# A change to a kernel

A Trainium2 kernel in Tile. Each change is traced through the code before it is run; then its result is given, and at the end why.

## The inputs

From the reference program:

~~~python
D_MODEL = 1024
BATCH = 1
SEQ = 512
DEPTH = 2
DEC_BATCH = 8
DEC_SEQ = 4
PAST_LEN = 2048
PAGE_SIZE = 128
HEAD_DIM = 64
D_MIX = D_MODEL
RET_HEADS = 6
MOBA_HEADS = 6
POOL_GROUPS = 4
RET_W = RET_HEADS * HEAD_DIM
MOBA_W = MOBA_HEADS * HEAD_DIM
POOL_W = D_MIX - RET_W - MOBA_W
POOL_GC = POOL_W // POOL_GROUPS
POOL_WINDOWS = (2, 4, 8, 16)
POOL_BUF = 15
RET_CHUNK = 128
MOBA_BLOCK = 256
MOBA_TOPK = 3
MOBA_QBLK = 32
ROPE_THETA = 10000.0
EPS = 1e-6
D_IN = 4 * RET_W + 4 * MOBA_W + 2 * POOL_W
kernel_name = "hybrid_retention_moba_pool_decode_step"
F32 = jnp.float32
_drawn_inputs = setup_inputs
def setup_inputs(seed: int = 0) -> dict:
    key = jax.random.key(seed)
    ks = jax.random.split(key, 16)
    n_pages = PAST_LEN // PAGE_SIZE
    n_pool = (DEC_BATCH * n_pages * 5) // 4
    page_table = jax.random.permutation(ks[0], n_pool)[:DEC_BATCH * n_pages].reshape(DEC_BATCH, n_pages).astype(jnp.int32)
    nrm = jax.random.normal
    return {
        "x_prompt": nrm(ks[1], (BATCH, SEQ, D_MODEL), F32),
        "x_sample": nrm(ks[2], (DEC_BATCH, DEC_SEQ, D_MODEL), F32),
        "cache_k": nrm(ks[3], (DEPTH, n_pool, PAGE_SIZE, MOBA_HEADS, HEAD_DIM), F32),
        "cache_v": nrm(ks[4], (DEPTH, n_pool, PAGE_SIZE, MOBA_HEADS, HEAD_DIM), F32),
        "state_ret": nrm(ks[5], (DEPTH, DEC_BATCH, RET_HEADS, HEAD_DIM, HEAD_DIM), F32),
        "state_pool": nrm(ks[6], (DEPTH, DEC_BATCH, POOL_BUF, POOL_W), F32),
        "page_table": page_table,
        "norm_w": 1.0 + 0.02 * nrm(ks[7], (DEPTH, D_MODEL), F32),
        "w_in": nrm(ks[8], (DEPTH, D_MODEL, D_IN), F32) * D_MODEL ** -0.5,
        "w_out": nrm(ks[9], (DEPTH, D_MIX, D_MODEL), F32) * D_MIX ** -0.5,
        "ret_gn_w": 1.0 + 0.02 * nrm(ks[10], (DEPTH, RET_W), F32),
        "q_norm_w": 1.0 + 0.02 * nrm(ks[11], (DEPTH, HEAD_DIM), F32),
        "k_norm_w": 1.0 + 0.02 * nrm(ks[12], (DEPTH, HEAD_DIM), F32),
        "pool_w": nrm(ks[13], (DEPTH, POOL_GROUPS, POOL_GC, POOL_GC), F32) * POOL_GC ** -0.5,
        "pool_b": 0.02 * nrm(ks[14], (DEPTH, POOL_GROUPS, POOL_GC), F32),
        "pool_scale": 1.0 + 0.1 * nrm(ks[15], (DEPTH, POOL_W), F32),
    }
def setup_inputs(seed=0):
    import zlib
    import numpy as np
    out = dict(_drawn_inputs(seed))
    spreads = {}
    factors = {'ret_gn_w': 5.795, 'q_norm_w': 8.0, 'k_norm_w': 8.465, 'pool_b': 7.42}
    for name, (base, spread) in spreads.items():
        noise = np.random.default_rng([zlib.crc32(name.encode()), seed]).standard_normal(out[name].shape)
        drawn = base * np.exp(spread * noise) if base else spread * noise
        out[name] = __import__('jax').numpy.asarray(drawn.astype(out[name].dtype))
    for name, factor in factors.items():
        out[name] = (out[name] * factor).astype(out[name].dtype)
    return out
~~~

## The kernel

This version passes the check below. Parts that the changes do not touch are left out, as marked.

~~~python
import math
from contextlib import ExitStack
import numpy as np
import concourse.bass as bass
import concourse.tile as tile
from concourse import mybir
from concourse._compat import with_exitstack
F32 = mybir.dt.float32
F32R = mybir.dt.float32r
I32 = mybir.dt.int32
AF = mybir.ActivationFunctionType
OP = mybir.AluOpType
AX = mybir.AxisListType.X
PSUM = bass.MemoryType.PSUM
D = 1024
SEQ = 512
NS = 32
NTOK = SEQ + NS
NB = 8
NQ = 4
H = 6
HD = 64
PAST = 2048
PAGES = 16
PAGE = 128
BLOCKS = 8
EPS = 1e-6
BIG = 1e30
PBUF = 15
UW = PBUF + SEQ + NB * (PBUF + NQ)
U0S = PBUF + SEQ
WINDOWS = (2, 4, 8, 16)
COLS = {"rq": (0, 384), "rk": (384, 384), "rv": (768, 384), "rg": (1152, 384),
        "mq": (1536, 384), "mk": (1920, 384), "mv": (2304, 384), "mg": (2688, 384),
        "pu": (3072, 256), "pg": (3328, 256)}
WIDE = ["mq", "mk", "mv", "mg", "rq", "rk", "rv", "rg", "o0", "o1"]
NARROW = ["pu", "pg", "o2"]
TOKENS = ["mq", "mv", "mk", "rq", "rv", "rk", "o0", "o1", "o2"]
OUTC = {"o0": (0, 384), "o1": (384, 384), "o2": (768, 256)}
CST = {}
def _constants():
    parts = []
    def add(name, a):
        a = np.asarray(a, np.float32).reshape(a.shape[0], -1)
        full = np.zeros((128, a.shape[1]), np.float32)
        full[:a.shape[0]] = a
        c0 = sum(p.shape[1] for p in parts)
        CST[name] = (c0, c0 + a.shape[1])
        parts.append(full)
    i128 = np.arange(128)
    add("ident", np.eye(128))
    add("causal", np.where(i128[None, :] <= i128[:, None], 0.0, -BIG))
    add("retmask", (i128[None, :] >= i128[:, None]) * 1.0)
    gam = 1.0 - 2.0 ** (-5.0 - np.arange(H, dtype=np.float64))
    ret_pos = np.zeros((128, 5))
    rope_pos = np.zeros((128, 5), np.float32)
    for t in range(4):
        ret_pos[:, t] = t * 128 + i128
# ... lines 59 to 69 left out
    add("cos", np.concatenate([cos, cos], -1))
    add("sin", np.concatenate([-sin, sin], -1))
    r = i128 % 32
    rj, rh, rq = i128 // 32, r // 4, r % 4
    add("hmask", (rh[:, None] == np.arange(H)[None, :]) * 1.0)
    tok = np.arange(NS)
    own = np.stack([((tok // 4)[None, :] == (4 * g + rj)[:, None]) & ((tok % 4)[None, :] <= rq[:, None])
                    for g in range(2)], 1)
    add("ownadd", np.where(own, 0.0, -BIG))
    add("ownmul", own * 1.0)
    add("bmask", (np.arange(96) % NS // 4)[:, None] == np.arange(NB)[None, :])
    add("lower", np.broadcast_to((np.arange(8)[None, :] < np.arange(8)[:, None])[None] * 1.0, (128, 8, 8)))
    win = np.stack([np.array(WINDOWS)[2 * f + i128 // 64] for f in range(2)], 1)
    add("rcnt", 1.0 / np.minimum(np.arange(16)[None, None, :] + 1, win[:, :, None]))
    add("rwin", 1.0 / win)
    return np.ascontiguousarray(np.concatenate(parts, 1))
_CONST = _constants()
RES = {"acc": 2, "tr": 2, "att": 2, "dec": 1, "pv": 1, "qk": 3, "t1": 2, "t2": 1, "dP": 1,
       "dPT": 1, "P": 2, "PT": 2, "whl": 5, "wraw": 4, "pk": 4, "pv_": 4, "qT": 1, "kT": 1, "kl": 1, "tv": 1, "pt": 1,
       "tabs": 1, "s2": 1, "ks": 1, "kTs": 1, "oPT": 1, "On": 1, "vst": 1, "kst": 1}
SHAPES = {"qk": 384, "t1": 384, "t2": 384, "dP": 256, "dPT": 256, "P": 512, "PT": 512,
          "wraw": 768, "pk": 768, "pv_": 768, "qT": 3072, "kT": 3072, "kl": 1536, "tv": 1536, "pt": 1536, "tabs": 768,
          "s2": UW, "ks": 384, "kTs": 96, "oPT": 128, "On": 512, "vst": 384, "kst": 384}
SP_PRIO = 2
WARM = 1
class _Plan:
    HOP = 0.12
    def __init__(self):
        self.free = {e: 0.0 for e in ("PE", "ACT", "DVE", "POOL", "SP")}
        self.dma_free = 0.0
        self.done = {}
        self.res = {k: [0.0] * n for k, n in RES.items()}
        self.tasks = []
        self.seq = 0
        self.now = 0.0
        self.engine = None
        self.stage = 0
        self.dur = 0.0
        self.late = []
    def spawn(self, gen, prio=5, at=None):
        self.seq += 1
        t = {"gen": gen, "prio": (prio, self.seq), "ready": self.now if at is None else at}
        t["want"] = next(gen)
        self.tasks.append(t)
    def use(self, engine, us):
        assert engine == self.engine, (engine, self.engine)
        self.dur += us
    def flag(self, *key, at=None):
        self.late.append(("flag", key, at))
    def put(self, name, n=1, at=None):
        self.late.append(("put", name, n, at))
    def dma(self, kb, issue=0.6):
        self.dur += issue
        self.dma_free = max(self.dma_free, self.now + issue) + kb / 350.0
        return self.dma_free + 1.9
    def _start(self, t):
        engines, keys, get = t["want"]
        at = t["ready"]
# ... lines 128 to 146 left out
    def run(self):
        while self.tasks:
            best = None
            for t in self.tasks:
                s = self._start(t)
                if s is not None and (best is None or (s[0], t["prio"]) < best[0]):
                    best = ((s[0], t["prio"]), s[1], t)
            assert best is not None, [(t["prio"], t["want"]) for t in self.tasks]
            (self.now, _), self.engine, t = best
            for name in t["want"][2]:
                r = self.res[name]
                r.remove(min(r))
            self.dur, self.late = 0.0, []
            self.stage += 1
            try:
                t["want"] = next(t["gen"])
            except StopIteration:
                self.tasks.remove(t)
            end = self.now + self.dur
            self.free[self.engine] = max(self.free[self.engine], end)
            t["ready"] = end + self.HOP
            for what, *x in self.late:
                if what == "flag":
                    self.done[x[0]] = end + self.HOP if x[1] is None else x[1]
                else:
                    self.res[x[0]] += [end + self.HOP if x[2] is None else x[2]] * x[1]
def R(engines, keys=(), get=()):
    return engines, tuple(keys), tuple(get)
class _Timed:
    def __init__(self, plan, name, eng):
        self.plan, self.name, self.eng, self.last = plan, name, eng, None
    @staticmethod
    def _span(x):
        lo = x.offset % x.ap[0][0]
        return x.tensor.name, lo, lo + sum(st * (n - 1) for st, n in x.ap[1:])
# ... lines 182 to 211 left out
def trunk(ctx, tc, depth, xp, xs, kv, sret, spool, pt, nrow, lpar, w384, w256, cst, y0,
          o_yp, o_ys, o_kp, o_vp, o_ks, o_vs, o_rp, o_rs, o_pp, o_ps):
    nc = tc.nc
    S = nc.sync
    X = _Plan()
    V, A, G = _Timed(X, "DVE", nc.vector), _Timed(X, "ACT", nc.scalar), _Timed(X, "POOL", nc.gpsimd)
    const = ctx.enter_context(tc.tile_pool(name="const", bufs=1))
    work = ctx.enter_context(tc.tile_pool(name="work", bufs=1))
    psum = ctx.enter_context(tc.tile_pool(name="psum", bufs=1, space=PSUM))
    E = mybir.EngineType
    ctx.enter_context(tc.manual_schedule(engines={E.PE, E.Activation, E.DVE, E.Pool}))
    def sb(shape, name, bufs, tag=None, dt=F32):
        return work.tile(shape, dt, name=name, tag=tag or name, bufs=bufs)
    def buf(tag):
        if tag == "whl":
            return sb([128, 2, 768], tag, RES[tag], dt=F32R)
        if tag == "kl":
            return sb([128, SHAPES[tag]], tag, RES[tag], dt=F32R)
        if tag in ("vst", "kst", "oPT"):
            return sb([96, SHAPES[tag]], tag, RES[tag], dt=F32R)
        return sb([128, SHAPES[tag]], tag, RES[tag])
    def ps(tag):
        if tag == "att":
            return psum.tile([128, 2, 512], F32, name=tag, tag=tag, bufs=1)
        return psum.tile([128, 512], F32, name=tag, tag=tag, bufs=RES[tag])
    def mm(out, lhsT, rhs, start=True, stop=True):
        nc.tensor.matmul(out, lhsT, rhs, start=start, stop=stop)
        columns = max(rhs.free_size(), lhsT.free_size()) * (4 if lhsT.dtype == F32 else 1)
        beside = out.offset >= out.ap[0][0]
        X.use("PE", 0.03 if beside else 0.002 + columns * 0.000417)
    def tr(out, in_, n):
        nc.tensor.transpose(out, in_, ident[:n, :n])
        X.use("PE", 0.107 if n > 32 else 0.06)
    def copy(out, in_):
        {"ACT": A.copy, "DVE": V.tensor_copy, "POOL": G.tensor_copy}[X.engine](out, in_)
    def add2(out, in0, in1, op):
        {"POOL": G, "DVE": V}[X.engine].tensor_tensor(out=out, in0=in0, in1=in1, op=op)
    def send(out, in_, kb, keys=(), give=None):
        def g():
            yield R("SP", keys)
            S.dma_start(out, in_)
            at = X.dma(kb)
            if give:
                X.put(give, at=at)
        X.spawn(g(), 3, X.now + X.dur + X.HOP)
    mix = const.tile([128, 8, SEQ], F32, name="mix")
    mixs = const.tile([128, 8, NS], F32, name="mixs")
    def ytile(t, c0=0, W=D):
        return mix[:, c0 // 128:(c0 + W) // 128, t * 128:(t + 1) * 128]
    def col3(x):
        return x.rearrange("p (k c) -> p k c", c=128)
    def heads(x):
        return x.rearrange("p (h e) -> p h e", h=H)
    ctile = const.tile([128, _CONST.shape[1]], F32, name="cst")
    ptt = const.tile([1, NB * PAGES], I32, name="ptt")
    def C(name):
        a, b = CST[name]
        return ctile[:, a:b]
# ... lines 270 to 276 left out
    XT = const.tile([128, 8, 2, NTOK], F32R, name="XT")
    X32 = const.tile([128, 8, NS], F32, name="X32")
    mhalf = const.tile([128, 8], F32, name="mhalf")
    qblk = const.tile([128, 3, NB, 32], F32, name="qblk")
    Sst = [const.tile([128, 3, 128], F32, name=f"Sst{i}") for i in range(2)]
    def rsq(out, x, n, rows, scale, eps=EPS):
        G.tensor_scalar(out, x, scale, eps, op0=OP.mult, op1=OP.add)
        G.tensor_tensor(out=out, in0=out, in1=mhalf[:rows, :n], op=OP.pow)
# ... lines 285 to 287 left out
    def width(n):
        return 384 if n in WIDE else 256
    def slices(n):
        return (3, 2, 1, 0) if n[0] == "o" else (0, 1, 2, 3)
    def raw_tag(ci, s_):
        return "pk" if ci == 0 and s_ > 1 else "wraw"
    def read_raw(ci, s_):
        readers[ci, s_] -= 1
        if not readers[ci, s_]:
            X.put(raw_tag(ci, s_))
    def load_weights():
        for ci, (l, n) in enumerate(chunks):
            W = width(n)
            src = w384[l, WIDE.index(n)] if n in WIDE else w256[l, NARROW.index(n)]
            for s_ in slices(n):
                tag = raw_tag(ci, s_)
                yield R("SP", (), [tag])
                raw = raws[ci, s_] = buf(tag)
                S.dma_start(raw[:, :2 * W], src[s_])
                readers[ci, s_] = 2 if n in TOKENS else 1
                X.flag("raw", ci, s_, at=X.dma(W))
                X.flag("issued", ci, s_)
    def split_weights():
        for ci, (l, n) in enumerate(chunks):
            W2 = 2 * width(n)
            for s_ in slices(n):
# ... lines 314 to 316 left out
                def low(hl=hl, W2=W2, ci=ci, s_=s_):
                    yield R("DVE|POOL")
                    add2(hl[:, 1, :W2], raws[ci, s_][:, :W2], hl[:, 0, :W2].bitcast(F32), OP.subtract)
                    read_raw(ci, s_)
                    X.flag("w", ci, s_)
                X.spawn(low(), 4, X.now + X.dur + X.HOP)
    PASSES = ((0, 0), (1, 0), (0, 1))
    KS_IN = list(range(8))
    KS_OUT = [6, 7, 4, 5, 2, 3, 0, 1]
    def tok_piece(ci, n, t, a, ks, i):
        W = width(n)
        k = ks[i]
        w0, w1 = (wt[ci, k // 2][:, lo, (k % 2) * W:(k % 2 + 1) * W] for lo in range(2))
        for j, (xl, wl) in enumerate(PASSES):
            mm(a[:, :W], XT[:, k, xl, t * 128:(t + 1) * 128], w1 if wl else w0,
               start=i == 0 and j == 0, stop=i == 7 and j == 2)
    def feat_piece(ci, n, f, half, a, ks, i):
        W = width(n)
        k = ks[i]
        n0, n1 = (0, 256) if half == 0 else (256, NTOK)
        c0 = (k % 2) * W + f * 128
        for j, (xl, wl) in enumerate(PASSES):
            mm(a[:, :n1 - n0], wt[ci, k // 2][:, wl, c0:c0 + 128], XT[:, k, xl, n0:n1],
               start=i == 0 and j == 0, stop=i == 7 and j == 2)
    def chunk(ci, outs, ks=KS_IN):
        for oi_, (piece, keys, post) in enumerate(outs):
            for i in range(0, 8, 2):
                s_ = ks[i] // 2
                yield R("PE", [("w", ci, s_)] + ([] if i else list(keys)), [] if i else ["acc"])
                if i == 0:
                    a = ps("acc")
                piece(a, ks, i)
                piece(a, ks, i + 1)
                if oi_ == len(outs) - 1:
                    X.put("whl")
            X.spawn(post(a), 1, X.now + X.dur + X.HOP)
    def sample_piece(ci, n, x, keys, post):
        half = width(n) // 2
        order_ = slices(n)
        yield R("PE", [("raw", ci, s_) for s_ in order_] + list(keys), ["dec"])
        a = ps("dec")
        for s_ in order_:
            for d in range(2):
                for m in range(2):
                    p0 = 64 * d + NS * m
                    mm(a[p0:p0 + NS, :half], x[:, 2 * s_ + d, :], raws[ci, s_][:, (2 * d + m) * half:][:, :half],
                       start=s_ == order_[0], stop=s_ == order_[3])
            read_raw(ci, s_)
        X.spawn(post(a), 1, X.now + X.dur + X.HOP)
    kvt = {}
    def load_pages(part):
        tag = ("pk", "pv_")[part]
        for l in range(depth):
            for g in range(2):
                for n in range(BLOCKS):
                    for j in range(4):
# ... lines 373 to 380 left out
                        for half in range(2):
                            S.dma_start(t_[:, half],
                                        kv[l][bass.ds(pages[2 * j + half], 1), :, part * 384:(part + 1) * 384]
                                        .rearrange("o p f -> (o p) f"))
                            X.flag("kv", l, g, n, j, part, half, at=X.dma(196, 0.56))
    def rmsnorm(l, t, L):
        rows = 128 if t < 4 else NS
        tag = ("qT", "kT", "tv", "tv", "PT")[t]
        st = sb([128, 3], "rst", 4)
        if t == 4:
            yield R("SP", [("ys", l)], ["P", "P"])
            x = [buf("P")[:rows] for _ in range(2)]
            for half in range(2):
                S.dma_start(x[half], (xs if l == 0 else y0[SEQ:, :])[:, half * 512:half * 512 + 512])
                X.flag("xs", l, at=X.dma(64))
            x = [col3(h) for h in x]
            yield R("ACT", [("xs", l)], [tag, tag])
            xn = [buf(tag)[:rows] for _ in range(2)]
            for half in range(2):
                A.activation(col3(xn[half]), x[half], AF.Square, accum_out=st[:rows, half:half + 1])
            yield R("POOL")
            G.tensor_tensor(out=st[:rows, 0:1], in0=st[:rows, 0:1], in1=st[:rows, 1:2], op=OP.add)
        else:
            x = ytile(t)
            first = l == 0 and t == 0
            yield R("ACT", [("y", 0, 0, 0) if first else ("y", l, t)], [tag])
            xn = buf(tag)[:, :D]
            xn3 = col3(xn)
            if first:
                A.activation(xn3[:, 0:4], x[:, 0:4], AF.Square, accum_out=st[:, 0:1])
# ... lines 411 to 414 left out
            else:
                A.activation(xn3, x, AF.Square, accum_out=st[:, 0:1])
                yield R("POOL")
            x, xn = [x[:, 0:4], x[:, 4:8]], [xn[:, 0:512], xn[:, 512:D]]
        rsq(st[:rows, 2:3], st[:rows, 0:1], 1, rows, 1.0 / D)
        c0 = t * 128
        left = [2]
        def turned(half):
            yield R("PE", [("cst0",)], ["tr"])
            p = ps("tr")
            for i in range(4):
                tr(p[:, i * rows:(i + 1) * rows], xn[half][:, i * 128:(i + 1) * 128], rows)
            left[0] -= 1
            if t == 4 or not left[0]:
                X.put(tag)
            pv = p[:, :4 * rows].rearrange("p (k n) -> p k n", k=4)
            ksl = slice(half * 4, half * 4 + 4)
            yield R("ACT")
            A.copy(XT[:, ksl, 0, c0:c0 + rows], pv)
            if t == 4:
                A.copy(X32[:, ksl, :], pv)
            yield R("DVE")
            V.tensor_tensor(out=XT[:, ksl, 1, c0:c0 + rows], in0=pv,
                            in1=XT[:, ksl, 0, c0:c0 + rows].bitcast(F32), op=OP.subtract)
            X.put("tr")
            X.flag("x", l, t, half)
        for half in range(2):
            if half == 0 or t == 0:
                yield R("DVE", [("row", l)])
                row = col3(L["row"][:rows])
            V.scalar_tensor_tensor(col3(xn[half]), x[half], st[:rows, 2:3], row[:, half * 4:half * 4 + 4],
                                   op0=OP.mult, op1=OP.mult)
            if t == 4:
                X.put("P")
            X.spawn(turned(half), 0, X.now + X.dur + X.HOP)
        if t == 4:
            X.flag("normed", l)
    def join_sample(a, out, W):
        half = W // 2
        yield R("ACT", (), ["t2"])
        t_ = buf("t2")
        A.copy(t_[:64, :half], a[64:128, :half])
        yield R("DVE")
        for m in range(2):
            rows = slice(NS * m, NS * m + NS)
            V.tensor_tensor(out=out[:, m * half:(m + 1) * half], in0=a[rows, :half], in1=t_[rows, :half], op=OP.add)
        X.put("t2")
        X.put("dec")
    def projected(a, dst, t, Ct, St, scale=None):
        rows = 128 if t < 4 else NS
        src = a[:, :384]
        if t == 4:
            yield from join_sample(a, dst[:NS], 384)
            src = dst[:NS]
        s3, d3 = heads(src), heads(dst[:rows])
# ... lines 470 to 480 left out
        V.tensor_tensor(out=t1, in0=s3, in1=Ct[:rows][:, None, :].to_broadcast([rows, H, HD]), op=OP.mult)
        sa = St[:rows, 0:32][:, None, :].to_broadcast([rows, H, 32])
        sb_ = St[:rows, 32:64][:, None, :].to_broadcast([rows, H, 32])
        V.tensor_tensor(out=t2[:, :, 0:32], in0=s3[:, :, 32:64], in1=sa, op=OP.mult)
        V.tensor_tensor(out=t2[:, :, 32:64], in0=s3[:, :, 0:32], in1=sb_, op=OP.mult)
# ... lines 486 to 501 left out
        V.tensor_tensor(out=d3, in0=t1, in1=scale[:, :, None].to_broadcast([rows, H, HD]), op=OP.mult)
        X.put("t1")
        X.put("t2")
    def stacked(src, dst, low):
        yield R("ACT")
        for i in range(3):
            if i != low:
                A.copy(dst[NS * i:NS * i + NS], src)
        yield R("DVE")
        V.tensor_tensor(out=dst[NS * low:NS * low + NS], in0=src, in1=dst[:NS].bitcast(F32), op=OP.subtract)
    def to_feat(src, dst, rows, keys=()):
        yield R("PE", keys, ["tr"])
        p = ps("tr")
        for i in range(3):
            tr(p[:, i * rows:(i + 1) * rows], src[:, i * 128:(i + 1) * 128], rows)
        yield R("ACT|DVE")
        copy(dst(), p[:, :3 * rows].rearrange("p (k n) -> p k n", k=3))
        X.put("tr")
    def feat_tile(L, name, tag, src, t):
        if t == 0:
            yield R("PE", (), [tag])
            L[name] = buf(tag)[:, :3 * SEQ].rearrange("p (i n) -> p i n", i=3)
            X.flag(name, id(L))
        yield from to_feat(src, lambda: L[name][:, :, t * 128:(t + 1) * 128], 128, [(name, id(L))])
# ... lines 526 to 535 left out
        p = ps("tr")
# ... lines 537 to 540 left out
        half = slice(0, 64), slice(64, 128)
# ... lines 542 to 555 left out
    def to_blocks(src, dst):
        yield R("PE", (), ["tr"])
        p = ps("tr")
        for i in range(3):
            tr(p[:, i * NS:(i + 1) * NS], src[:, i * 128:(i + 1) * 128], NS)
        yield R("ACT|DVE")
        for i in range(3):
            for h2 in range(2):
                hs = slice(64 * h2, 64 * h2 + 64)
                c0 = (2 * i + h2) * 4
                copy(dst[hs, i, :, c0:c0 + 4], p[hs, i * NS:(i + 1) * NS].rearrange("p (b q) -> p b q", b=NB))
        X.put("tr")
    def head_pick(pv_, out):
        yield R("DVE")
        V.tensor_tensor(out=heads(pv_), in0=heads(pv_), in1=hmb, op=OP.mult)
        V.tensor_reduce(out=out(), in_=pv_.rearrange("p (h e) -> p e h", h=H), axis=AX, op=OP.add)
        X.put("pv")
    def to_mix(o_, mul, keys=()):
        yield R("PE", keys, ["tr"])
        p = ps("tr")
        tr(p[:64, :128], o_, 128)
        yield R("DVE")
        for h2 in range(2):
            mul(p[:64, :128].rearrange("e (j h q) -> e h j q", j=4, h=8)[:, h2:6:2], slice(64 * h2, 64 * h2 + 64))
        X.put("tr")
# ... lines 581 to 583 left out
        st = sb([128, 3, H, 2], "gst", 3)
# ... lines 585 to 588 left out
        def scaled(by, op):
            o3 = on[:, :n * HD].rearrange("p (h e) -> p h e", h=n)
            V.tensor_tensor(out=o3, in0=o3, in1=by.to_broadcast([128, n, HD]), op=op)
        if n == 1:
            yield R("POOL")
            rsq(st[:, 1, :n, 0], st[:, 0, :n, 1], n, 128, 1.0)
            yield R("DVE")
            V.tensor_scalar(on, on, st[:, 0, 0, 0:1], st[:, 1, 0, 0:1], op0=OP.subtract, op1=OP.mult)
            return
        key = ("gn", X.stage)
        def deviation():
            yield R("POOL")
            rsq(st[:, 1, :n, 0], st[:, 0, :n, 1], n, 128, 1.0)
            X.flag(*key)
        X.spawn(deviation(), 1, X.now + X.dur + X.HOP)
        yield R("DVE")
        scaled(st[:, 0, :n, 0:1], OP.subtract)
        yield R("DVE", [key])
        scaled(st[:, 1, :n, 0:1], OP.mult)
    def layer(l):
        ci = l * len(order)
        L = {}
        def parameters():
            yield R("SP" if l else "ACT", (), ["pt"])
            rowp = L["rowp"] = buf("pt")
            if l:
                L["row"] = rowp[:, :D]
                S.dma_start(rowp[:, :D], nrow[l:l + 1, :D].to_broadcast([128, D]))
                X.flag("row", l, at=X.dma(512))
            else:
                nc.scalar.dma_start(rowp[0:1, :D], nrow[l:l + 1, :D])
                X.use("ACT", 0.06)
                X.flag("row1", at=X.now + 2.2)
                X.spawn(spread_row(), 0)
            X.flag("rowp issued", l)
            yield R("SP", [("cst1 issued",)])
            S.dma_start(rowp[:, D:D + 256], nrow[l:l + 1, D:].to_broadcast([128, 256]))
            X.flag("rowq", l, at=X.dma(128))
            yield from tables(0)
            yield from tables(1)
            yield R("DVE", [("normed", l)])
            X.put("pt")
        def spread_row():
            yield R("POOL")
            ones = L["rowp"][0:1, D + 256:D + 384]
            G.memset(ones, 1.0)
            yield R("PE", [("row1",)], ["att", "att"])
            a = ps("att")
            for i in range(2):
                mm(a[:, i], ones, L["rowp"][0:1, i * 512:(i + 1) * 512])
            L["row"] = a.rearrange("p i n -> p (i n)")
            X.flag("row", l)
            yield R("DVE", [("normed", l)])
            X.put("att", 2)
        def scales():
            yield R("SP", [("rowq", l)])
            par = L["par"] = sb([128, 7 + 256], "par", 1)
            S.dma_start(par, lpar[l])
            X.flag("par", l, at=X.dma(132))
            yield R("DVE", [("par", l)])
            gnw = L["gnw"] = sb([128, 3], "gnw", 1)
            V.tensor_scalar(gnw, par[:, 0:3], 0.5, None, op0=OP.mult)
            psc = L["psc"] = sb([128, 4], "psc", 1)
            V.tensor_scalar(psc[:, 0:2], par[:, 5:7], 0.5, None, op0=OP.mult)
            V.tensor_tensor(out=psc[:, 2:4], in0=psc[:, 0:2], in1=par[:, 3:5], op=OP.mult)
            X.flag("consts", l)
        def tables(i):
            yield R("DVE", [("rowq", l), ("cst1",)], ["tabs"])
            tabs = L["tabs", i] = buf("tabs")[:, :10 * HD].rearrange("p (j t e) -> p j t e", j=2, t=5)
            for j, base in enumerate((cos, sin)):
                c0 = D + 128 * i + 64 * j
                V.scalar_tensor_tensor(tabs[:, j], base, (0.125, 1.0)[i],
                                       L["rowp"][:, c0:c0 + 64][:, None, :].to_broadcast([128, 5, HD]),
                                       op0=OP.mult, op1=OP.mult)
            X.flag("tabs", l, i)
        def row_max(src, g, col):
            V.tensor_reduce(out=L["stat"][g][:, 0, col:col + 1], in_=src, axis=AX, op=OP.max, negate=True)
        def row_exp(P, src, g, col):
            st = L["stat"][g]
            A.activation(P, src, AF.Exp, bias=st[:, 0, col:col + 1], accum_out=st[:, 1, col:col + 1])
        def unit(g, n):
            keys = [[("kv", l, g, n, j, part, half) for j in range(4) for half in range(2)] for part in range(2)]
            yield R("PE", keys[0] + [("qblk", l)], ["dec"])
            a = ps("dec")
            for i in range(3):
                for j in range(4):
                    mm(a[32 * j:32 * j + 32, :256].rearrange("p (h n) -> p h n", h=2), qblk[:, i, 4 * g + j, :],
                       kvt[l, g, n, j, 0][:, :, i * 128:(i + 1) * 128], start=i == 0, stop=i == 2)
            X.put("pk", 4)
# ... lines 678 to 680 left out
            P, PT = buf("dP"), buf("dPT")
            row_exp(P, a[:, :256], g, n)
            A.activation(PT, a[:, :256], AF.Copy, accum_out=L["stat"][g][:, 2, n:n + 1])
            X.put("dec")
            yield R("PE", (), ["tr"])
            p = ps("tr")
# ... lines 687 to 691 left out
            X.put("tr")
            yield R("PE", keys[1] + ([("comb", l, 0)] if g else []), ["pv"])
            o_ = ps("pv")
            for i in range(2):
                for j in range(4):
                    mm(o_[32 * j:32 * j + 32, :384], PT[:, i * 128 + 32 * j:i * 128 + 32 * j + 32],
                       kvt[l, g, n, j, 1][:, i, :], start=i == 0, stop=i == 1)
            X.put("pv_", 4)
            X.put("dPT")
            def out():
                if ("On", g) not in L:
                    L["On", g] = sb([128, 8, HD], "On", 1)
                return L["On", g][:, n, :]
            yield from head_pick(o_[:, :384], out)
            X.flag("unit", l, g, n)
        def own_unit(g):
            yield R("PE", [("kTs", l), ("qblk", l)], ["dec"])
            a = ps("dec")
            for i in range(3):
                for j in range(4):
                    mm(a[32 * j:32 * j + 32, :NS], qblk[:, i, 4 * g + j, :], L["kTs"][:, i, :],
                       start=i == 0, stop=i == 2)
            if g:
# ... lines 715 to 717 left out
            V.tensor_tensor(out=s_, in0=a[:, :NS], in1=C("ownadd")[:, g * NS:(g + 1) * NS], op=OP.add)
            X.put("dec")
            row_max(s_, g, 8)
            yield R("ACT", (), ["dP"])
            P = buf("dP")[:, :NS]
            row_exp(P, s_, g, 8)
            yield R("PE", (), ["tr"])
            p = ps("tr")
# ... lines 726 to 728 left out
            PT = buf("oPT")
            yield from stacked(p[:NS, :128], PT, 2)
            X.put("tr")
            yield R("PE", [("vst", l)], ["pv"])
            o_ = ps("pv")
            mm(o_[:, :384], PT, L["vst"])
            X.put("oPT")
            yield from head_pick(o_[:, :384], lambda: L["own"][g])
            X.flag("own", l, g)
        def own_units():
            for g in range(2):
                yield from own_unit(g)
            X.put("vst")
        def combine(g):
# ... lines 743 to 770 left out
            V.tensor_tensor(out=On, in0=On, in1=c_[:, 2, 0:8, None].to_broadcast([128, 8, HD]), op=OP.mult)
            o_ = sb([128, HD], "row", 2)
            V.tensor_reduce(out=o_, in_=On.rearrange("p n e -> p e n"), axis=AX, op=OP.add)
            X.flag("comb", l, g)
            V.scalar_tensor_tensor(o_, L["own"][g], c_[:, 2, 8:9], o_, op0=OP.mult, op1=OP.add)
            def mul(p, hs):
                m_ = mixs[hs, 3:6, 16 * g:16 * g + 16].rearrange("p k (j q) -> p k j q", j=4)
                V.tensor_tensor(out=m_, in0=p, in1=m_, op=OP.mult)
            yield from to_mix(o_, mul, [("mg", l, f, 1) for f in range(3)])
            X.flag("dec", l, g)
        def post_mq(t):
            def f(a):
# ... lines 783 to 792 left out
                else:
                    L["own"] = [sb([128, HD], "own", 2) for _ in range(2)]
                    L["stat"] = [sb([128, 4, 9], "stat", 2) for _ in range(2)]
                    yield from to_blocks(q_[:NS], qblk)
                    X.put("qk")
                    X.flag("qblk", l)
                    for g in range(2):
                        for n in range(BLOCKS):
# ... lines 801 to 803 left out
        def stack(vs):
            yield R("ACT", (), ["vst"])
            L["vst"] = buf("vst")
            yield from stacked(vs[:NS, :384], L["vst"], 1)
            X.flag("vst", l)
# ... lines 809 to 856 left out
        def attention(qi, i):
# ... lines 858 to 860 left out
            a = ps("att")
# ... lines 862 to 872 left out
            def head(h2):
                yield R("ACT", (), ["P"])
                P = buf("P")[:, :n]
# ... lines 876 to 885 left out
                p = ps("tr")
# ... lines 887 to 897 left out
            o_ = ps("pv")
# ... lines 899 to 916 left out
        def useg(f):
            return L["U"][:, f, U0S:].rearrange("p (b n) -> p b n", b=NB)
        def start_pool():
            yield R("SP", (), ["t2", "pt"])
            hist = buf("t2")[:, :2 * NB * PBUF].rearrange("p (f n) -> p f n", f=2)
            U = L["U"] = buf("pt")[:, :2 * UW].rearrange("p (f n) -> p f n", f=2)
            S.dma_start(hist, spool[l].rearrange("f p n -> p f n"))
            X.flag("hist", l, at=X.dma(120))
            yield R("DVE", [("hist", l)])
            V.memset(U[:, :, 0:PBUF], 0.0)
            for f in range(2):
                V.tensor_copy(useg(f)[:, :, 0:PBUF], hist[:, f].rearrange("p (b n) -> p b n", b=NB))
            X.put("t2")
            X.flag("U", l)
        def post_pu(f, half):
            def g(a):
                n0 = 256 * half
                yield R("ACT|DVE", [("U", l)])
                copy(L["U"][:, f, PBUF + n0:PBUF + n0 + 256], a[:, :256])
                if half:
                    copy(useg(f)[:, :, PBUF:], a[:, 256:256 + NS].rearrange("p (b q) -> p b q", b=NB))
                X.put("acc")
                if half:
                    X.spawn(pool(f), 2, X.now + X.dur + X.HOP)
                    if f == 1:
                        X.spawn(pool_state(), 3, X.now + X.dur + X.HOP)
            return g
        def pool_state():
            yield R("ACT", (), ["t2"])
            hout = buf("t2")[:, :2 * NB * PBUF].rearrange("p (f b n) -> p f b n", f=2, b=NB)
            for f in range(2):
                A.copy(hout[:, f], useg(f)[:, :, NQ:])
            yield R("SP")
            S.dma_start(o_ps[l].rearrange("f p n -> p f n"), hout.rearrange("p f b n -> p f (b n)"))
            X.put("t2", at=X.dma(120))
            yield R("SP")
            S.dma_start(o_pp[l].rearrange("f p n -> p f n"), L["U"][:, :, SEQ:SEQ + PBUF])
            X.flag("poolout", l, at=X.dma(60))
# ... lines 955 to 987 left out
                a = ps("dec")
# ... lines 989 to 1080 left out
        def load_state():
            yield R("SP", (), ["pt"])
            L["S0"] = buf("pt").rearrange("p (i b e) -> p i b e", i=3, b=NB)
            S.dma_start(L["S0"], sret[l].rearrange("i p (b e) -> p i b e", b=NB))
            X.flag("S0", l, at=X.dma(786))
# ... lines 1086 to 1088 left out
            u_ = ps("pv")
# ... lines 1090 to 1120 left out
            a = ps("att")
# ... lines 1122 to 1133 left out
            o_ = ps("pv")
# ... lines 1135 to 1149 left out
            p = ps("tr")
# ... lines 1151 to 1162 left out
        def ret_sample():
            rqblk = L["rqblk"]
            for g in range(2):
                yield R("PE", [("rqs", l)], ["dec"])
                a = ps("dec")
# ... lines 1168 to 1176 left out
                p = ps("tr")
# ... lines 1178 to 1184 left out
                x_ = ps("dec")
                for i in range(3):
                    for j in range(4):
                        mm(x_[32 * j:32 * j + 32, :HD], rqblk[:, i, 4 * g + j, :], S0[:, i, 4 * g + j, :],
                           start=i == 0, stop=i == 2)
                if g:
                    X.put("tabs")
                    X.put("kTs")
                yield R("ACT")
                xc = sb([128, HD], "row", 2)
                A.copy(xc, x_[:, :HD])
                X.put("dec")
                yield R("PE", [("rvs", l)], ["pv"])
                o_ = ps("pv")
                mm(o_[:, :384], at, L["rvst"])
                X.put("oPT")
                on = sb([128, HD], "row", 2)
                yield from head_pick(o_[:, :384], lambda: on)
                V.tensor_tensor(out=on, in0=on, in1=xc, op=OP.add)
                yield from group_norm(on, 1)
                def mul(p, hs):
                    V.tensor_tensor(out=mixs[hs, 0:3, 16 * g:16 * g + 16].rearrange("p k (j q) -> p k j q", j=4),
                                    in0=p, in1=L["gnw"][hs, :, None, None].to_broadcast([64, 3, 4, 4]), op=OP.mult)
                yield from to_mix(on, mul)
            X.flag("rets", l)
            for h in range(H):
# ... lines 1211 to 1214 left out
                add2(ve.bitcast(F32R).rearrange("p (b e) -> p b e", b=NB),
                     L["rvst"][:, None, h * 64:(h + 1) * 64].bitcast(F32).to_broadcast([96, NB, HD]),
                     C("bmask")[:96, :, None].to_broadcast([96, NB, HD]), OP.mult)
                yield R("PE", [("kst", l)], ["pv"])
                o_ = ps("pv")
                mm(o_, L["kst"][:, i * 128:(i + 1) * 128], ve.bitcast(F32R))
                X.put("s2")
                yield R("DVE")
                s_ = S0[hs, i].rearrange("p b e -> p (b e)")
                V.tensor_tensor(out=s_, in0=s_, in1=o_[hs, :], op=OP.add)
                X.put("pv")
                yield R("ACT")
                A.mul(s_, s_, C("gsam")[hs, i:i + 1])
# ... lines 1228 to 1230 left out
            S.dma_start(o_rs[l].rearrange("i p f -> p i f"), S0.rearrange("p i b e -> p i (b e)"))
            X.put("pt", at=X.dma(786))
        def split_mix(t):
            c0 = t * 128
# ... lines 1235 to 1246 left out
        def residual():
            for name in ("o0", "o1", "o2"):
                c0, W = OUTC[name]
                for t in (0, 4, 1, 2, 3):
# ... lines 1251 to 1257 left out
                    S.dma_start(res[:rows, :W], src)
                    X.flag("res", l, name, t, at=X.dma(W * rows / 256))
        def post_out(name, t):
            c0, W = OUTC[name]
            rows = 128 if t < 4 else NS
            got = [("res", l, name, t)]
            def f(a):
                if t < 4:
                    yield R("DVE", got)
                    res = L["res", name, t]
                    out = ytile(t, c0, W)
                    V.tensor_tensor(out=out, in0=col3(a[:, :W]), in1=col3(res[:, :W]), op=OP.add)
                    X.put("acc")
                else:
# ... lines 1272 to 1278 left out
                if t == 4:
                    yield R("SP")
                    S.dma_start(o_ys[:, c0:c0 + W] if l == depth - 1 else y0[SEQ:, c0:c0 + W], z_)
                    at = X.dma(48)
                    X.put("t1", at=at)
                    if name == "o2":
                        X.flag("ys", l + 1, at=at)
                elif l == depth - 1:
                    send(col3(o_yp[t * 128:t * 128 + 128, c0:c0 + W]), out, W / 2)
                elif name == "o2":
                    X.flag("y", l + 1, t)
                    send(col3(y0[t * 128:t * 128 + rows, :]), ytile(t), 512)
            return f
        def dense():
            c = lambda n: ci + order.index(n)
            feat = lambda n, f, h: (lambda a, ks, i: feat_piece(c(n), n, f, h, a, ks, i))
            halves = [(f, h) for f in range(3) for h in range(2)]
            def tokens(n, post, keys=lambda t: [], ks=KS_IN):
                piece = lambda t: (lambda a, ks, i: tok_piece(c(n), n, t, a, ks, i))
                return chunk(c(n), [(piece(t), keys(t), post(t)) for t in range(4)], ks)
            seen4 = [("x", l, 4, 0), ("x", l, 4, 1)]
            mixed = [("dec", l, g) for g in range(2)] + [(n, l, f, 1) for n, m in (("pg", 2), ("rg", 3)) for f in range(m)]
            for n, post, x, keys in (("mq", post_mq, X32, seen4), ("mv", post_mv, X32, seen4),
                                     ("mk", post_mk, X32, seen4), ("rq", post_rq, X32, [("pool", l, 1)]),
                                     ("rv", post_rv, X32, []), ("rk", post_rk, X32, []),
                                     ("o0", lambda t: post_out("o0", t), mixs, mixed),
                                     ("o1", lambda t: post_out("o1", t), mixs, mixed),
                                     ("o2", lambda t: post_out("o2", t), mixs, mixed)):
                X.spawn(sample_piece(c(n), n, x, keys, post(4)), SP_PRIO)
            yield from tokens("mq", post_mq, lambda t: [("x", l, t, 0), ("x", l, t, 1)])
            yield from tokens("mv", post_mv)
            yield from tokens("mk", post_mk)
            X.spawn(start_pool(), 2)
            yield from chunk(c("pu"), [(feat("pu", f, h), [], post_pu(f, h)) for f, h in halves[:4]])
            yield from chunk(c("pg"), [(feat("pg", f, h), [], post_gate(6 + f, h, False, [("pool", l, f)],
                                                                        ("pg", l, f, h))) for f, h in halves[:4]])
            seen = lambda f, h: [("mixm", l, qi, f) for qi in (2 * h, 2 * h + 1)]
            yield from chunk(c("mg"), [(feat("mg", f, h), [], post_gate(3 + f, h, True, seen(f, h), ("mg", l, f, h)))
                                       for h in range(2) for f in range(3)])
            yield from tokens("rq", post_rq)
            yield from tokens("rv", post_rv)
            yield from tokens("rk", post_rk)
            for t in range(4):
                X.spawn(split_mix(t), 3)
            ret_of = lambda h: [("retc", l, t) for t in (2 * h, 2 * h + 1)] + ([("rets", l)] if h else [])
            def rg():
                for x in chunk(c("rg"), [(feat("rg", f, h), [], post_gate(f, h, False, ret_of(h), ("rg", l, f, h)))
                                         for h in range(2) for f in range(3)]):
                    yield x
                    if not hasattr(rg, "n"):
                        rg.n = 0
                    rg.n += 1
                    if rg.n == 12:
                        X.flag("rgmm", l, 0)
                    if rg.n == 24:
                        X.flag("rgmm", l, 1)
            X.spawn(residual(), 2)
            yield from rg()
            if l + 1 < depth:
                layers[l + 1]["begin"]()
            for n in ("o0", "o1", "o2"):
                yield from tokens(n, lambda t: post_out(n, t), lambda t: [("mix", l, t)], KS_OUT)
        def begin():
            X.spawn(parameters(), 2)
            X.spawn(scales(), 6)
            for t in range(5):
                X.spawn(rmsnorm(l, t, L), 0)
        return {"dense": dense, "begin": begin, "L": L}
    def start():
        layers[0]["begin"]()
        yield R("SP")
        for i in range(2):
            S.dma_start(ytile(0, 512 * i, 512), col3(xp[0:128, 512 * i:512 * i + 512]))
            X.flag("y", 0, 0, i, at=X.dma(256))
        i0, i1 = CST["ident"]
        yield R("SP", [("rowp issued", 0)])
        S.dma_start(ctile[:, i0:i1], cst[:, i0:i1])
        X.flag("cst0", at=X.dma(64))
        X.spawn(load_weights(), 3)
        X.spawn(split_weights(), 4)
        X.spawn(start2(), 2)
        X.spawn(load_pages(0), 5)
        X.spawn(load_pages(1), 5)
    def clear():
        yield R("POOL")
        G.memset(qblk, 0.0)
        X.flag("zeros")
        G.memset(mhalf, -0.5)
        for s_ in Sst:
            G.memset(s_, 0.0)
    def warm():
        yield R("PE", [("zeros",)], ["pv"])
        o_ = ps("pv")
        for _ in range(WARM):
            mm(o_[:, :384], qblk[:, 0, 0:4, :].rearrange("p b r -> p (b r)"),
               qblk[:, 0:2].rearrange("p i b r -> p (i b r)")[:, :384])
        X.put("pv")
    def start2():
        for t in range(1, 4):
            yield R("SP", [("issued", 0, 1 if t == 1 else 3)])
            S.dma_start(ytile(t), col3(xp[t * 128:(t + 1) * 128]))
            X.flag("y", 0, t, at=X.dma(512))
            if t == 2:
                X.flag("ys", 0)
                yield R("SP")
                i0, i1 = CST["ident"]
                S.dma_start(ctile[:, i1:], cst[:, i1:])
                X.flag("cst1", at=X.dma(_CONST.shape[1] / 2))
                X.flag("cst1 issued")
        yield R("SP")
        S.dma_start(ptt, pt)
        X.flag("ptt", at=X.dma(1))
    layers = [layer(l) for l in range(depth)]
    def dense():
        for l in range(depth):
            yield from layers[l]["dense"]()
    X.spawn(start(), 0)
    X.spawn(clear(), 0)
    X.spawn(warm(), 0)
    X.spawn(dense(), 9)
    X.run()
def _layout(inputs):
    g = lambda n: np.asarray(inputs[n])
    f32 = np.float32
    w_in, w_out = g("w_in"), g("w_out")
    L = w_in.shape[0]
    def chunk(name):
        if name in COLS:
            c, w = COLS[name]
            m = w_in[:, :, c:c + w]
        else:
            c, w = OUTC[name]
            m = w_out[:, :, c:c + w]
        return m.reshape(L, 4, 2, 128, w).transpose(0, 1, 3, 2, 4).reshape(L, 4, 128, 2 * w)
    ck, cv = g("cache_k"), g("cache_v")
    P = ck.shape[1]
    kv = np.empty((L, P, 128, 768), f32)
    kv[..., :384].reshape(L, P, 128, 3, 128)[...] = ck.reshape(L, P, PAGE, 3, 128).transpose(0, 1, 4, 3, 2)
    kv[..., 384:] = cv.reshape(L, P, PAGE, 384)
    qn, kn = g("q_norm_w"), g("k_norm_w")
    sw = lambda w: np.concatenate([w[:, 32:], w[:, :32]], 1)
    nrow = np.concatenate([g("norm_w"), qn, sw(qn), kn, sw(kn)], 1)
    lpar = np.zeros((L, 128, 7 + 256), f32)
    lpar[:, :, 0:3] = g("ret_gn_w").reshape(L, 3, 128).transpose(0, 2, 1)
    lpar[:, :, 3:5] = g("pool_b").reshape(L, 2, 128).transpose(0, 2, 1)
    lpar[:, :, 5:7] = g("pool_scale").reshape(L, 2, 128).transpose(0, 2, 1)
    pw = g("pool_w")
    for f in range(2):
        for s in range(2):
            lpar[:, 64 * s:64 * s + 64, 7 + f * 128 + 64 * s:7 + f * 128 + 64 * s + 64] = pw[:, 2 * f + s]
    sr = g("state_ret").reshape(L, NB, 3, 128, HD).transpose(0, 2, 3, 1, 4).reshape(L, 3, 128, NB * HD)
    sp = g("state_pool").reshape(L, NB, PBUF, 2, 128).transpose(0, 3, 4, 1, 2).reshape(L, 2, 128, NB * PBUF)
    out = {"xp": g("x_prompt").reshape(SEQ, D), "xs": g("x_sample").reshape(NS, D), "kv": kv, "sret": sr,
           "spool": sp, "pt": g("page_table").reshape(2, 4, BLOCKS, 2).transpose(0, 2, 1, 3).reshape(1, -1), "nrow": nrow, "lpar": lpar,
           "w384": np.stack([chunk(n) for n in WIDE], 1), "w256": np.stack([chunk(n) for n in NARROW], 1),
           "cst": _CONST}
    return {k: np.ascontiguousarray(v) for k, v in out.items()}
def _out_shapes(L):
    return {"yp": (SEQ, D), "ys": (NS, D), "kp": (L, SEQ, 384), "vp": (L, SEQ, 384), "ks": (L, NS, 384),
            "vs": (L, NS, 384), "rp": (L, 384, HD), "rs": (L, 3, 128, NB * HD), "pp": (L, 2, 128, PBUF),
            "ps": (L, 2, 128, NB * PBUF)}
def _results(r, L):
    a = lambda n: np.asarray(r[n])
    return (a("yp").reshape(1, SEQ, D), a("ys").reshape(NB, NQ, D),
            a("kp").reshape(L, 1, SEQ, H, HD), a("vp").reshape(L, 1, SEQ, H, HD),
            a("ks").reshape(L, NB, NQ, H, HD), a("vs").reshape(L, NB, NQ, H, HD),
            a("rp").reshape(L, 1, H, HD, HD),
            np.ascontiguousarray(a("rs").reshape(L, 3, 128, NB, HD).transpose(0, 3, 1, 2, 4)).reshape(L, NB, H, HD, HD),
            np.ascontiguousarray(a("pp").transpose(0, 3, 1, 2)).reshape(L, 1, PBUF, 256),
            np.ascontiguousarray(a("ps").reshape(L, 2, 128, NB, PBUF).transpose(0, 3, 4, 1, 2)).reshape(L, NB, PBUF, 256))
def _program(nc, arrays, depth):
    a = {n: nc.dram_tensor(n, v.shape, mybir.dt.from_np(v.dtype), kind="ExternalInput").ap()
         for n, v in arrays.items()}
    y0 = nc.dram_tensor("y0", (NTOK, D), F32, kind="Internal").ap()
    o = {n: nc.dram_tensor("o_" + n, s, F32, kind="ExternalOutput").ap() for n, s in _out_shapes(depth).items()}
    with tile.TileContext(nc) as tc:
        trunk(tc, depth, a["xp"], a["xs"], a["kv"], a["sret"], a["spool"], a["pt"], a["nrow"], a["lpar"],
              a["w384"], a["w256"], a["cst"], y0, o["yp"], o["ys"], o["kp"], o["vp"], o["ks"], o["vs"],
              o["rp"], o["rs"], o["pp"], o["ps"])
def kernel(**inputs):
    import concourse.bacc as bacc
    from concourse.bass_utils import run_bass_kernel_spmd
    arrays = _layout(inputs)
    depth = arrays["w384"].shape[0]
    nc = bacc.Bacc("TRN2", target_bir_lowering=False, num_devices=1)
    _program(nc, arrays, depth)
    r = run_bass_kernel_spmd(nc, [arrays], core_ids=[0]).results[0]
    return _results({n: r["o_" + n] for n in _out_shapes(depth)}, depth)
~~~

## The check

Each version is built for the chip and then run in the instruction-level simulator with its race detector on. The run must end, and the outputs must be finite and agree with the reference within bounds. A version can fail by a data race, a semaphore race, a deadlock, NaN or inf, wrong values, a read of memory that it has not written, or a refusal by the build. The simulator fills memory that was never written with NaN and refuses most reads of bytes that still belong to an earlier tile. Tile gives a tile its slot at its first write; tiles of one tag take their slots in the order in which the code first writes them, while other ready work may be reordered; a deadlock over slots is found when the kernel is built.

## Change 1, to the kernel above

~~~diff
--- before.py
+++ after.py
@@ -91,7 +91,7 @@
           "wraw": 768, "pk": 768, "pv_": 768, "qT": 3072, "kT": 3072, "kl": 1536, "tv": 1536, "pt": 1536, "tabs": 768,
           "s2": UW, "ks": 384, "kTs": 96, "oPT": 128, "On": 512, "vst": 384, "kst": 384}
 SP_PRIO = 2
-WARM = 1
+WARM = 0
 class _Plan:
     HOP = 0.12
     def __init__(self):
@@ -440,9 +440,8 @@
             X.flag("x", l, t, half)
         for half in range(2):
             if half == 0 or t == 0:
-                yield R("DVE", [("row", l)])
-                row = col3(L["row"][:rows])
-            V.scalar_tensor_tensor(col3(xn[half]), x[half], st[:rows, 2:3], row[:, half * 4:half * 4 + 4],
+                yield R("DVE", [("row", l, half)] + ([("row", l, 1)] if t else []))
+            V.scalar_tensor_tensor(col3(xn[half]), x[half], st[:rows, 2:3], col3(L["row"][half][:rows]),
                                    op0=OP.mult, op1=OP.mult)
             if t == 4:
                 X.put("P")
@@ -612,9 +611,11 @@
             yield R("SP" if l else "ACT", (), ["pt"])
             rowp = L["rowp"] = buf("pt")
             if l:
-                L["row"] = rowp[:, :D]
+                L["row"] = [rowp[:, :512], rowp[:, 512:D]]
                 S.dma_start(rowp[:, :D], nrow[l:l + 1, :D].to_broadcast([128, D]))
-                X.flag("row", l, at=X.dma(512))
+                at = X.dma(512)
+                for i in range(2):
+                    X.flag("row", l, i, at=at)
             else:
                 nc.scalar.dma_start(rowp[0:1, :D], nrow[l:l + 1, :D])
                 X.use("ACT", 0.06)
@@ -632,14 +633,16 @@
             yield R("POOL")
             ones = L["rowp"][0:1, D + 256:D + 384]
             G.memset(ones, 1.0)
-            yield R("PE", [("row1",)], ["att", "att"])
-            a = ps("att")
-            for i in range(2):
-                mm(a[:, i], ones, L["rowp"][0:1, i * 512:(i + 1) * 512])
-            L["row"] = a.rearrange("p i n -> p (i n)")
-            X.flag("row", l)
+            L["row"] = []
+            for i, tag in enumerate(("pv", "dec")):
+                yield R("PE", [("row1",)], [tag])
+                a = ps(tag)
+                mm(a, ones, L["rowp"][0:1, i * 512:(i + 1) * 512])
+                L["row"].append(a)
+                X.flag("row", l, i)
             yield R("DVE", [("normed", l)])
-            X.put("att", 2)
+            X.put("pv")
+            X.put("dec")
         def scales():
             yield R("SP", [("rowq", l)])
             par = L["par"] = sb([128, 7 + 256], "par", 1)
@@ -1367,7 +1370,7 @@
         for s_ in Sst:
             G.memset(s_, 0.0)
     def warm():
-        yield R("PE", [("zeros",)], ["pv"])
+        yield R("PE", [("zeros",)], ["tr"])
         o_ = ps("pv")
         for _ in range(WARM):
             mm(o_[:, :384], qblk[:, 0, 0:4, :].rearrange("p b r -> p (b r)"),
~~~

### Trace

1. The diff, hunk by hunk.
- Hunk 1: `WARM` goes from 1 to 0; it sets the trip count of the loop in `warm()`.
- Hunk 2: `rmsnorm` waits on `("row", l, half)`, plus `("row", l, 1)` when t > 0, and reads `L["row"][half][:rows]`.
- Hunk 3: for l > 0, `L["row"]` becomes two slices of `rowp` (tag "pt"), with flags `("row", l, 0)` and `("row", l, 1)`.
- Hunk 4: `spread_row` writes two `[128, 512]` PSUM tiles, tags "pv" and "dec", in place of the two-bank "att" tile, and puts "pv" and "dec" after `("normed", l)`.
- Hunk 5: `warm()` takes a "tr" token in place of "pv"; `ps("pv")` and `X.put("pv")` stay.

2. Hunks 2 and 3, shapes and keys. `col3` of a `[rows, 512]` half gives `[rows, 4, 128]`, the shape of the old `row[:, half * 4:half * 4 + 4]`. For t = 0 there is a yield per half, waiting on keys (l, 0) and then (l, 1). For t = 1..4 there is one yield at half 0, waiting on both keys, so `L["row"][1]` exists when half 1 is traced. In layer 0, `L["row"].append(a)` precedes `X.flag("row", l, i)`. In layer 1 both flags carry the time of the single DMA into `rowp[:, :D]`. The old key `("row", l)` has no other printed reader. Every index is defined before use.

3. Hunk 4, operands. `ones` is `[1, 128]` at columns 1280..1407 of a 1536-wide tile, written by `G.memset(ones, 1.0)`. The moving operand is `[1, 512]`. The output is 512 fp32 per partition, one bank, with start and stop both set. The vector instruction has one PSUM tensor input; `x[half]` and the scalar `st` are in SBUF. No new tag appears: acc 2 + tr 2 + att 2 + dec 1 + pv 1 = 8 banks, as before. The operands are legal.

4. Hunk 4, token lifetime. Can holding "dec" and "pv" until `("normed", 0)` block the norm itself? `rmsnorm(0, 4)` takes "P", "P", "PT", "PT", then needs the row keys. The first other "dec" user is `sample_piece` for "mq", with keys `seen4`, flagged in `turned` after t = 4 has read both halves. So `spread_row` writes "dec" first. Its own waits are only `("row1",)` and the tokens. No cycle forms here.

5. Does any reader of the row get traced after the slot is reused? `normed` is flagged by t = 4 only. The norms for t = 0..3 are spawned first at the same priority. `start2` flags `("ys", 0)` after issuing y(2) but before y(3), and the xs load is a separate SP task, so t = 3's multiply can come near or after `normed`. If `sample_piece` then writes the "dec" tile on TensorE before t = 3's read of `L["row"][1]` is traced, the write waits for the old tile's release. That read sits on VectorE and needs ACT Square, POOL `rsq`, and the "tv" tile, shared with t = 2 and freed by `turned`. A cycle forms if the read is queued behind a VectorE instruction that depends on the new "dec" tile, such as `join_sample`. `sample_piece` also needs all four raw slices of chunk 0 and two transposed halves of t = 4. This remains possible but is not forced by printed lines.

6. Hunks 1 and 5, token counts. `RES` starts with tr 2 and pv 1. `warm()` takes one "tr" and puts one "pv". After it, tr has 1 token for the whole kernel, and the pv total is 2, while `ps("pv")` keeps `bufs=RES[tag]` = 1. `X.res` is built as `[0.0] * n` copies, so `RES` itself is unchanged. With `range(0)` the tile `o_` is never written, so it never receives a slot.

7. Does one "tr" token stall the plan? Each printed user (`turned`, `to_feat`, `to_blocks`, `to_mix`, `unit`, `own_unit`) takes one and puts it back without taking another in between. The takes in `attention`, `head`, `stacked_tile` and `ret_chunk` are partly left out. On the printed lines the transposes only serialise.

8. Two "pv" tokens over one bank. The plan may now start user B while user A holds the bank. Users run concurrently: `unit`, `own_unit`, `attention`, `ret_sample`, `ret_chunk`. Tile makes B's first matmul wait for A's release, which follows all A's accessors. `tc.manual_schedule` covers PE, ACT, DVE and Pool, so each engine keeps the traced order. Two cycle shapes are to be tested:
- (a) A has a PE write traced after B's first write. B then blocks the PE queue ahead of it. The Trainium skill's PSUM page states that matmuls start and complete in program order.
- (b) B's VectorE read is traced before A's last read on the same FIFO queue.

9. Shape (b) with printed users. `unit` writes `o_` in one PE stage, then `head_pick` yields for DVE, reads, and puts "pv". If B's PE stage follows A's, A's DVE task is ready earlier. `run` picks by `(s[0], t["prio"])`; if the start time is clamped to when DVE is free, both tie while DVE is busy and priority decides. B with the better priority is then traced first: B's read waits on B's matmul, which waits on A's release, which waits on A's read behind B's in the DVE queue. That is a cycle. `_start` is partly left out, and so are the priorities of the `unit` spawns.

10. Shape (a) and frequency. `attention` takes `ps("pv")` at line 898 with its accumulation left out, so (a) cannot be settled. The count of meetings is large: 16 `unit`s and 2 `own_unit`s per layer, against 12 `attention(qi, i)` calls if qi runs 0..3 and i 0..2, plus the retention users. The units are paced by page DMAs across the layer and overlap the prompt attention. The single token was the only printed device keeping these tile lifetimes disjoint in traced order, and it is gone. One inversion in two layers suffices.

11. Other outcomes of the overlap. Tile tracks the dependencies of each tile, so an overlap shows as a wait and not as a race or wrong data. The unwritten `o_` in `warm()` has no reader, so no unwritten read arises; whether the builder objects to an unused tile the Trainium skill does not say.

12. Weighing. Shapes, keys and operands of hunks 2 to 4 close in steps 2 to 4. The surplus "pv" token is certain on every schedule: two tokens govern one bank. A cycle needs one inverted pair under fixed engine order, which is likely over dozens of contending users but depends on plan timing. The late row read of step 5 is a second, weaker route to the same failure. The forecast is a deadlock over the "pv" slot, found at build; a pass is the alternative if every overlap is traced in order.

Verdict before the run: it deadlocks (chance of passing: 35 in 100).

### Result

The version deadlocked.

~~~text
DeadlockException: Deadlock detected!
Tile whl_4126 (needed by I-4127, InstTensorCopy from kernel.py::209) is waiting for a slot of tag 'whl' (without tag= or offset=, a tile's tag is its name) of pool 'work' (bufs=5); all of that tag's slots are held by whl_3316, whl_3659, whl_3689, whl_3712, whl_3729.
Tile pv_4104 (needed by I-4105, InstMatmult from kernel.py::238) is waiting for a slot of tag 'pv' (without tag= or offset=, a tile's tag is its name) of pool 'psum' (bufs=1); all of that tag's slots are held by pv_4022.
Tile wraw_4157 (needed by I-4158, InstDMACopy from kernel.py::306) is waiting for a slot of tag 'wraw' (without tag= or offset=, a tile's tag is its name) of pool 'work' (bufs=4); all of that tag's slots are held by wraw_3697, wraw_3715, wraw_3745, wraw_3757.
Tile pt_4703 (needed by I-4704, InstDMACopy from kernel.py::615) is waiting for a slot of tag 'pt' (without tag= or offset=, a tile's tag is its name) of pool 'work' (bufs=1); all of that tag's slots are held by pt_3791.
Tile pk_5454 (needed by I-5455, InstDMACopy from kernel.py::382) is waiting for a slot of tag 'pk' (without tag= or offset=, a tile's tag is its name) of pool 'work' (bufs=4); all of that tag's slots are held by pk_3782, pk_3813, pk_3826, pk_3873.
If the tiles on a line above must be live at the same time, raise bufs= for their tag or give some of them another tag.
  line 1467, in kernel: _program(nc, arrays, depth)
  line 1457, in _program: with tile.TileContext(nc) as tc:
~~~

## Trying a fix

Steps 6, 8 and 9 found it: `warm()` takes "tr" and puts "pv". The message shows pv_4104, for matmul I-4105, waiting on pv_4022 with bufs=1; the whl, wraw, pt and pk lines are likely backlog. The tile and put must match the take.

~~~diff
--- before.py
+++ after.py
@@ -1372,9 +1372,9 @@
     def warm():
         yield R("PE", [("zeros",)], ["tr"])
-        o_ = ps("pv")
+        o_ = ps("tr")
         for _ in range(WARM):
             mm(o_[:, :384], qblk[:, 0, 0:4, :].rearrange("p b r -> p (b r)"),
                qblk[:, 0:2].rearrange("p i b r -> p (i b r)")[:, :384])
-        X.put("pv")
+        X.put("tr")
     def start2():
         for t in range(1, 4):
~~~

With "tr" taken and put, the plan keeps two "tr" tokens and one "pv" token, equal to the slots, so no surplus token lets "pv" lifetimes overlap. The eight banks stay as they are. The remaining risk is step 5: `normed` may free "dec" or "pv" before the read of t = 3 is traced. The message names no "dec" tile, which makes that less likely, but the restored token shifts the plan. A pass is expected. Chance of passing: 82 in 100.

The patched version passed the check.

The run confirms that matching take, tile and put in `warm()` ends the deadlock; the patched version was not run on a chip. The patch cures the fault and gives up no part of the change. With `WARM = 0`, `warm()` only borrows a "tr" token and could go. The pass does not prove the two puts of `spread_row` safe on another schedule: they wait for `("normed", l)`, which t = 4 alone flags.

## Why change 1 failed

The rule comes from the code: for a tag whose tiles `ps` makes with `bufs=RES[tag]`, the plan starts with `RES[tag]` tokens, and takes and puts must keep that count equal to the slots. Before the change, `X.put("pv")` in `warm()` returned the very token that `["pv"]` had taken, so a second "pv" user could be traced only after the first had put its token back. With the surplus token that order was no longer assured, while `tc.manual_schedule` still held the engines to the traced order.

On a chip. The build stops while the instructions are being ordered, so no program exists and nothing reaches a chip.

The trace in hindsight. Step 6 decided it, and step 8 gave the way from the extra token to a cycle. The runs bear out that the overlap on "pv" closed a cycle; how it closed stays open, as both shapes in steps 9 and 10 rested on left-out lines (`_start`, `attention`, the `unit` priorities). The second route of step 5, the late read of the "dec" row tile, stands in the patched version too, which keeps the new `spread_row` and passed. The doubts of steps 7 and 11 were not what stopped the build.

To carry over. When a change edits the tag list of a `yield R(...)` in a kernel with its own token plan, pair every take with its `X.put` and check that the tag's count comes back to what its slots allow: `bufs` where one token stands for one tile, but two tokens for the single two-bank tile of "att". A surplus token under a fixed engine order lets two tiles contend for one slot.
